# A change to a kernel

A Trainium2 kernel in raw Bass. Each change is traced through the code before it is run; then its result is given, and at the end why.

## The inputs

From the reference program:

~~~python
D_MODEL = 1024
BATCH = 1
SEQ = 2048
DEPTH = 1
CTX_LEN = 256
GRID_W = 64
CONV_WIDTH = 512
HGRN_WIDTH = 512
MIX_WIDTH = CONV_WIDTH + HGRN_WIDTH
HGRN_HEAD_DIM = 128
HGRN_HEADS = HGRN_WIDTH // HGRN_HEAD_DIM
CONV_K = 31
CONV_PAD = (CONV_K - 1) // 2
CHUNK = 64
N_EXPERTS = 16
EXPERT_FF = D_MODEL
CAPACITY_FACTOR = 2
N_MOD = 6
EPS = 1e-6
OFF_CONV_A = 0
OFF_CONV_B = OFF_CONV_A + CONV_WIDTH
OFF_Q = OFF_CONV_B + CONV_WIDTH
OFF_I = OFF_Q + HGRN_WIDTH
OFF_FF = OFF_I + HGRN_WIDTH
OFF_FB = OFF_FF + HGRN_WIDTH
OFF_G = OFF_FB + HGRN_WIDTH
IN_COLS = OFF_G + HGRN_WIDTH
kernel_name = 'hymba_conformer_hgrn2_ecmoe_dit'
_drawn_inputs = setup_inputs
def setup_inputs(seed: int = 0) -> dict:
    key = jax.random.key(seed)
    ks = jax.random.split(key, 21)
    f32 = jnp.float32
    def nrm(k, shape, scale):
        return jax.random.normal(k, shape, f32) * scale
    return {
        'x': nrm(ks[0], (BATCH, SEQ, D_MODEL), 1.0),
        'c': nrm(ks[1], (BATCH, D_MODEL), 1.0),
        'ctx': nrm(ks[2], (BATCH, CTX_LEN, D_MODEL), 1.0),
        'c_ctx': nrm(ks[3], (D_MODEL,), 1.0),
        'ada_w': nrm(ks[4], (DEPTH, D_MODEL, N_MOD * D_MODEL), D_MODEL ** -0.5),
        'ada_b': nrm(ks[5], (DEPTH, N_MOD * D_MODEL), 0.02),
        'norm1_g': 1.0 + nrm(ks[6], (DEPTH, D_MODEL), 0.02),
        'w_in': nrm(ks[7], (DEPTH, D_MODEL, IN_COLS), D_MODEL ** -0.5),
        'conv_taps': nrm(ks[8], (DEPTH, CONV_K, CONV_WIDTH), CONV_K ** -0.5),
        'conv_bias': nrm(ks[9], (DEPTH, CONV_WIDTH), 0.02),
        'conv_ln_g': 1.0 + nrm(ks[10], (DEPTH, CONV_WIDTH), 0.02),
        'conv_ln_b': nrm(ks[11], (DEPTH, CONV_WIDTH), 0.02),
        'hgrn_lb_logits': nrm(ks[12], (DEPTH + 1, 2, HGRN_WIDTH), 0.5),
        'hgrn_norm_g': 1.0 + nrm(ks[13], (DEPTH, HGRN_WIDTH), 0.02),
        'w_out': nrm(ks[14], (DEPTH, MIX_WIDTH, D_MODEL), MIX_WIDTH ** -0.5),
        'norm2_g': 1.0 + nrm(ks[15], (DEPTH, D_MODEL), 0.02),
        'router_w': nrm(ks[16], (DEPTH, D_MODEL, N_EXPERTS), D_MODEL ** -0.5),
        'w_gate': nrm(ks[17], (DEPTH, N_EXPERTS, D_MODEL, EXPERT_FF), D_MODEL ** -0.5),
        'w_up': nrm(ks[18], (DEPTH, N_EXPERTS, D_MODEL, EXPERT_FF), D_MODEL ** -0.5),
        'w_down': nrm(ks[19], (DEPTH, N_EXPERTS, EXPERT_FF, D_MODEL), EXPERT_FF ** -0.5),
        'final_g': 1.0 + nrm(ks[20], (D_MODEL,), 0.02),
    }
def setup_inputs(seed=0):
    import zlib
    import numpy as np
    out = dict(_drawn_inputs(seed))
    spreads = {}
    factors = {'ctx': 6.908,
     'c_ctx': 5.569,
     'norm1_g': 2.703,
     'conv_bias': 16.882,
     'conv_ln_g': 34.736,
     'conv_ln_b': 38.463,
     'hgrn_norm_g': 13.742,
     'final_g': 8.747,
     'norm2_g': 8.0}
    for name, (base, spread) in spreads.items():
        noise = np.random.default_rng([zlib.crc32(name.encode()), seed]).standard_normal(out[name].shape)
        drawn = base * np.exp(spread * noise) if base else spread * noise
        out[name] = __import__('jax').numpy.asarray(drawn.astype(out[name].dtype))
    for name, factor in factors.items():
        out[name] = (out[name] * factor).astype(out[name].dtype)
    return out
~~~

## The kernel

This version passes the check below. Parts that the changes do not touch are left out, as marked.

~~~python
from contextlib import ExitStack
import concourse.bass as bass
from concourse import mybir
F32 = mybir.dt.float32
BF16 = mybir.dt.bfloat16
I32 = mybir.dt.int32
U32 = mybir.dt.uint32
U16 = mybir.dt.uint16
ACT = mybir.ActivationFunctionType
ALU = mybir.AluOpType
AX = mybir.AxisListType
P = 128
D = 1024
KD = D // P
T = 2048
TC = 256
NT = T // P
SEG = 512
NSEG = T // SEG
CW = 512
NCT = CW // P
HEADS = 4
TAPS = 31
PAD = (TAPS - 1) // 2
GW = 64
GH = T // GW
CH = 32
NE = 16
CAP = 2 * T // NE
EPS = 1e-6
COL_A, COL_B, COL_Q, COL_I, COL_FF, COL_FB, COL_G = [512 * j for j in range(7)]
ROWW = D + NE
NOT_A_SLOT = 1000.0
class Mem:
    def __init__(self, nc, ctx, side=None):
        self.nc, self.ctx, self.side = nc, ctx, side
    def sb(self, name, shape, dt=F32):
        return self.ctx.enter_context(self.nc.sbuf_tensor(name, shape, dt, side=self.side))
    def ps(self, name, shape, dt=F32):
        return self.ctx.enter_context(self.nc.psum_tensor(name, shape, dt))
    def sem(self, name):
        return self.nc.alloc_semaphore(name)
    def sems(self, name, n):
        return [self.sem(f"{name}{i}") for i in range(n)]
def wait(engine, sem, value):
    if not (isinstance(value, int) and value <= 0):
        engine.wait_ge(sem, value)
def peeled(engine, n, one):
    one(0)
    with engine.Fori(1, n) as i:
        one(i)
def triple(nc, out, pairs, first=True, last=True):
    n = len(pairs)
    for k, (lh, ll, rh, rl) in enumerate(pairs):
        nc.tensor.matmul(out, lh, rh, start=(first and k == 0), stop=False)
        nc.tensor.matmul(out, lh, rl, start=False, stop=False)
        ins = nc.tensor.matmul(out, ll, rh, start=False, stop=(last and k == n - 1))
    return ins
def modulate_stage(nc, K, I, scr, CW_, GW_):
    NCH = 4
    FIRST = 4
    RING = 4
    with nc.cleanup_on_exit(), ExitStack() as ctx:
        m = Mem(nc, ctx)
        cc = m.sb("cc", [P, 2, KD])
        cth = m.sb("cth", [P, 2, KD])
        csil = m.sb("csil", [P, 2, KD])
        cmix = m.sb("cmix", [P, KD, CH])
        gsel = m.sb("gsel", [P, 2])
        gall = m.sb("gall", [P, P])
        big = m.sb("big", [P, NCH, KD, SEG])
        modrow = m.sb("modrow", [P, 2 * D])
        adab = modrow[0:1].rearrange("p (n e) -> p n e", e=SEG)
        modc = m.sb("modc", [P, 2 * KD, 2])
        junk = m.sb("junk", [P, D], BF16)
        ss = m.sb("ss", [P, 2 + NT])
        rstd = m.sb("rstd", [P, 2 + NT])
        hf = m.sb("hf", [P, 4, SEG])
        hflat = hf[:].rearrange("p a n -> p (a n)")
        n1b = m.sb("n1b", [P, D])[:]
        xg1 = CW_.u[:].rearrange("p a t -> p (a t)").rearrange("p (n d) -> p n d", d=D)
        xc = CW_.st[:, 2:4].rearrange("p a k n -> p a (k n)")
        rb = big[:, NCH - 1].rearrange("p k e -> p (k e)").bitcast(BF16).rearrange("p (r a d) -> p r a d", r=RING, a=2)
        pm = K["pab"]
        pt = [K["pout"][i // 2][:, i % 2] for i in range(4)]
        shift = K["pout"][0][:].rearrange("p a n -> p (a n)")
        scale = K["pout"][1][:].rearrange("p a n -> p (a n)")
        c_in, adab_in, ada_in, n1_in = m.sem("c_in"), m.sem("adab_in"), m.sems("ada_in", NCH), m.sem("n1_in")
        xc_in, xg_in, xt_in = m.sem("xc_in"), m.sem("xg_in"), m.sems("xt_in", NT - FIRST)
        par_in, par_ps, par_ok = m.sem("par_in"), m.sem("par_ps"), m.sem("par_ok")
        NTAP = NCT * TAPS
        norms = [(I["conv_bias"][0], 0, NCT), (I["conv_ln_g"][0], NCT, NCT), (I["conv_ln_b"][0], 2 * NCT, NCT),
                 (I["hgrn_norm_g"][0], 3 * NCT, HEADS)]
        NROW = 3 * NCT + 5 * HEADS
        c_th, c_sil, c_mix = m.sem("c_th"), m.sem("c_sil"), m.sem("c_mix")
        mod_ps, mod_sb, modc_ps, modc_sb, bc_ps = (m.sem("mod_ps"), m.sem("mod_sb"), m.sem("modc_ps"), m.sem("modc_sb"),
                                                   m.sem("bc_ps"))
        ss_ok, std_ok, rstd_ok, xn_ok = m.sem("ss_ok"), m.sem("std_ok"), m.sem("rstd_ok"), m.sem("xn_ok")
        tp_ps, hf_ok, hi_ok, lod_ok, lop_ok = (m.sem("tp_ps"), m.sem("hf_ok"), m.sem("hi_ok"), m.sem("lod_ok"),
                                               m.sem("lop_ok"))
        hc_ok, hr_ok, h_ok, hr_hi, hr_lo, tr_in = (m.sem("hc_ok"), m.sem("hr_ok"), m.sem("h_ok"), m.sem("hr_hi"),
                                                   m.sem("hr_lo"), m.sems("tr_in", RING))
        ada_v = I["ada_w"][0].rearrange("(p k) e -> p k e", k=KD)
        SQ = [("x", 0), ("x", 4), ("x", 6), ("x", 8), ("x", 10), ("x", 12), ("x", 14), ("c", 0)]
        LOW_DVE, LOW_POOL = (1, 3), (0, 2, 4, 5, 6, 7)
        def row_of(what, i):
            if what == "c":
                return xc[:, i, :]
            if i < FIRST:
                return xg1[:, i, :]
            return big[:, i // 4 - 1].rearrange("p k e -> p (k e)").rearrange("p (n d) -> p n d", d=D)[:, i % 4, :]
        def column(what, i):
            return i if what == "c" else 2 + i
        def set_done(what, i):
            return SQ.index((what, i)) + 1
        def wait_low(engine, k):
            if k in LOW_DVE:
                engine.wait_ge(lod_ok, LOW_DVE.index(k) + 1)
            else:
                engine.wait_ge(lop_ok, LOW_POOL.index(k) + 1)
        def low(engine, k, done):
            engine.tensor_tensor(K["hlo"][:, k, TC:TC + SEG], hf[:, k % 4, :], K["hhi"][:, k, TC:TC + SEG], ALU.subtract)\
                .then_inc(done, 1)
        def ctx_low(engine, k):
            engine.tensor_tensor(K["hlo"][:, k, 0:TC], hflat[:, k * TC:(k + 1) * TC], K["hhi"][:, k, 0:TC], ALU.subtract)
        with nc.Block() as block:
            @block.sync
            def _(sp):
                def load_tile(i):
                    sp.dma_start(row_of("x", i), I["x"][0, i * P:(i + 1) * P, :]).then_inc(xt_in[i - FIRST], 16)
                def turn(i):
                    r = i % RING
                    dst = slice(TC + i * P, TC + (i + 1) * P)
                    for part, (out, done) in enumerate((("hhi", hr_hi), ("hlo", hr_lo))):
                        sp.wait_ge(done, i - FIRST + 1)
                        sp.dma_start_transpose(K[out][:, :, dst], rb[:, r, part]).then_inc(tr_in[r], 16)
                sp.dma_start(xg1, I["x"][0, 0:FIRST * P, :].rearrange("(n p) d -> p n d", p=P)).then_inc(xg_in, 16)
                for n in range(NCH):
                    if n == NCH - 1:
                        for s in range(2):
                            CW_.load(sp, s)
                    sp.dma_start(big[:, n], ada_v[:, :, n * SEG:(n + 1) * SEG]).then_inc(ada_in[n], 16)
                sp.wait_ge(mod_ps, 1)
                for i in range(4, 8):
                    load_tile(i)
                sp.dma_start(xc, I["ctx"][0].rearrange("(n p) d -> p n d", p=P)).then_inc(xc_in, 16)
                sp.wait_ge(mod_ps, 2)
                for i in range(8, 12):
                    load_tile(i)
                sp.wait_ge(mod_ps, 3)
                for i in range(12, 14):
                    load_tile(i)
                for i in range(FIRST, NT):
                    turn(i)
                    if i < 6:
                        load_tile(i + 10)
                sp.wait_ge(tp_ps, 2 * KD)
                for s in range(2, 4):
                    CW_.load(sp, s)
                for r in range(RING):
                    sp.wait_ge(tr_in[r], 32 * (NT - FIRST) // RING)
            @block.gpsimd
            def _(pool):
                pool.dma_start(hf[0:TAPS, 0, 0:NCT * P], I["conv_taps"][0]).then_inc(par_in, 16)
                for src, r, n in norms:
                    pool.dma_start(hf[r:r + n, 1, 0:P], src.rearrange("(c p) -> c p", p=P)).then_inc(par_in, 16)
                r = 3 * NCT + HEADS
                pool.dma_start(hf[r:r + 4 * HEADS, 1, 0:P], I["hgrn_lb_logits"].rearrange("l d (h p) -> (l d h) p", p=P))\
                    .then_inc(par_in, 16)
                def column_low(k):
                    pool.wait_ge(hf_ok, k + 1)
                    pool.wait_ge(hi_ok, k + 1)
                    low(nc.gpsimd, k, lop_ok)
                def tile_low(i):
                    pool.wait_ge(hr_hi, i - FIRST + 1)
                    nc.gpsimd.tensor_tensor(rb[:, i % RING, 1], row_of("x", i), rb[:, i % RING, 0], ALU.subtract)\
                        .then_inc(hr_lo, 1)
                for w in range(2):
                    pool.wait_ge(CW_.loaded[w], 16)
                    nc.gpsimd.tensor_copy(CW_.first[:, 0, w], CW_.st[:, w]).then_inc(CW_.hi_ok, 1)
                    pool.wait_ge(CW_.hi_ok, w + 1)
                    CW_.low(nc.gpsimd, w, CW_.first[:, 0, w], CW_.first[:, 1, w])
                for k in LOW_POOL:
                    column_low(k)
                for i in range(FIRST, NT):
                    tile_low(i)
                for k in range(0, KD, 2):
                    pool.wait_ge(hf_ok, KD + k + 1)
                    pool.wait_ge(hc_ok, k + 1)
                    ctx_low(nc.gpsimd, k)
            @block.scalar
            def _(act):
                act.dma_start(cc[:, 0, :], I["c"].rearrange("a (p k) -> (a p) k", k=KD)).then_inc(c_in, 16)
                act.dma_start(cc[:, 1, :], I["c_ctx"].rearrange("(p k) -> p k", k=KD)).then_inc(c_in, 16)
                act.dma_start(adab, I["ada_b"][:, 0:NCH * SEG].rearrange("a (n e) -> a n e", e=SEG)).then_inc(adab_in, 16)
                act.dma_start(n1b, I["norm1_g"][0].partition_broadcast(P)).then_inc(n1_in, 16)
                act.wait_ge(c_in, 32)
                nc.scalar.activation(cth[:], cc[:], ACT.Tanh, scale=0.5).then_inc(c_th, 1)
                squares = [0]
                def square(what, i):
                    col = column(what, i)
                    if squares[0]:
                        act.wait_ge(ss_ok, squares[0])
                    nc.scalar.activation(junk[:], row_of(what, i), ACT.Square, accum_out=ss[:, col:col + 1]).then_inc(ss_ok, 1)
                    squares[0] += 1
                def roots(what, i, n):
                    col = column(what, i)
                    act.wait_ge(ss_ok, squares[0])
                    act.wait_ge(K["const_ok"], K["n_const"])
                    nc.scalar.activation(ss[:, col:col + n], ss[:, col:col + n], ACT.Sqrt, bias=K["eps"][:, 0:1],
                                         scale=1.0 / D).then_inc(std_ok, 1)
                def tile_square(i):
                    act.wait_ge(xt_in[i - FIRST], 16)
                    square("x", i)
                    if i % 2:
                        roots("x", i - 1, 2)
                def tile_high(i):
                    act.wait_ge(h_ok, i - FIRST + 1)
                    if i >= FIRST + RING:
                        act.wait_ge(tr_in[i % RING], 32 * ((i - FIRST) // RING))
                    nc.scalar.activation(rb[:, i % RING, 0], row_of("x", i), ACT.Copy).then_inc(hr_hi, 1)
                def columns_out(k):
                    act.wait_ge(tp_ps, k + 1)
                    act.wait_ge(modc_sb, 3 if k < 4 else 4)
                    if k >= 4:
                        wait_low(act, k - 4)
                    nc.scalar.activation(hf[:, k % 4, :], pm[k % 3][:], ACT.Identity, bias=modc[:, k, 0:1],
                                         scale=modc[:, KD + k, 0:1]).then_inc(hf_ok, 1)
                def ctx_out(k):
                    act.wait_ge(tp_ps, KD + k + 1)
                    if k == 0:
                        act.wait_ge(lod_ok, len(LOW_DVE))
                        act.wait_ge(lop_ok, len(LOW_POOL))
                    nc.scalar.activation(hflat[:, k * TC:(k + 1) * TC], pm[2 + k % 2][:, 0:TC], ACT.Identity,
                                         bias=modc[:, k, 1:2], scale=modc[:, KD + k, 1:2]).then_inc(hf_ok, 1)
                def conv_tanh(n):
                    act.wait_ge(CW_.ab_ps, n + 1)
                    nc.scalar.activation(CW_.th[:, n], K["pab"][2 * n + 1][:], ACT.Tanh, scale=0.5).then_inc(CW_.b_th, 1)
                act.wait_ge(xg_in, 16)
                for i in range(FIRST):
                    square("x", i)
                roots("x", 0, FIRST)
                for k in range(4):
                    columns_out(k)
                for i in range(4, 7):
                    tile_square(i)
                for k in range(4, KD):
                    columns_out(k)
                tile_square(7)
                for i in range(4, 9):
                    tile_high(i)
                    tile_square(i + 4)
                conv_tanh(0)
                tile_high(9)
                tile_square(13)
                tile_high(10)
                tile_square(14)
                tile_square(15)
                act.wait_ge(xc_in, 16)
                for i in range(2):
                    square("c", i)
                roots("c", 0, 2)
                for i in range(11, 14):
                    tile_high(i)
                conv_tanh(1)
                tile_high(14)
                tile_high(15)
                for k in range(KD):
                    ctx_out(k)
            @block.vector
            def _(dve):
                dve.wait_ge(c_th, 1)
                nc.vector.scalar_tensor_tensor(csil[:], cth[:], 1.0, cc[:], ALU.add, ALU.mult).then_inc(c_sil, 1)
                dve.wait_ge(c_sil, 1)
                nc.vector.tensor_scalar(K["sil"][:], csil[:, 0, :], 0.5, None, ALU.mult).then_inc(c_mix, 1)
                for s in range(2):
                    nc.vector.tensor_scalar(cmix[:, :, 16 * s:16 * s + 16],
                                            csil[:, s, :].unsqueeze(2).broadcast_to([P, KD, 16]), 0.5, None,
                                            ALU.mult).then_inc(c_mix, 1)
                dve.wait_ge(K["const_ok"], K["n_const"])
                nc.vector.tensor_reduce(gsel[:], K["ident"][:].rearrange("p (g s e) -> p s e g", g=4, s=2)[:, :, 0, :], AX.X, ALU.add)\
                    .then_inc(c_mix, 1)
                dve.wait_ge(c_mix, 4)
                nc.vector.tensor_scalar(gall[:], K["ones"][:], gsel[:, 0:1], None, ALU.mult).then_inc(c_mix, 1)
                dve.wait_ge(par_ps, 1)
                rows = pt[3][:, NTAP:NTAP + NROW]
                at = lambda r, n: rows[:, r:r + n]
                nc.vector.tensor_scalar(CW_.taps[:].rearrange("p c k -> p (c k)"), pt[3][:, 0:NTAP], 0.5, None, ALU.mult)\
                    .then_inc(par_ok, 1)
                nc.vector.tensor_copy(CW_.cb[:], at(0, NCT)).then_inc(par_ok, 1)
                nc.vector.tensor_scalar(CW_.lg[:].rearrange("p a c -> p (a c)"), at(NCT, 2 * NCT), 0.5, None, ALU.mult)\
                    .then_inc(par_ok, 1)
                lbd = GW_.lbd[:].rearrange("p d h -> p (d h)")
                nc.vector.tensor_copy(lbd, at(3 * NCT + HEADS, 2 * HEADS)).then_inc(par_ok, 1)
                nc.vector.tensor_scalar(GW_.ng[:], at(3 * NCT, HEADS), 0.5, None, ALU.mult).then_inc(GW_.lb_ok, 1)
                dve.wait_ge(par_ok, 4)
                nc.vector.tensor_tensor(lbd, lbd, at(3 * NCT + 3 * HEADS, 2 * HEADS), ALU.subtract).then_inc(GW_.lb_ok, 1)
                sets = [0]
                def inverse(what, i, n):
                    col = column(what, i)
                    dve.wait_ge(std_ok, set_done(what, i))
                    nc.vector.reciprocal(rstd[:, col:col + n], ss[:, col:col + n]).then_inc(rstd_ok, 1)
                    sets[0] += 1
                    dve.wait_ge(rstd_ok, sets[0])
# ... lines 305 to 321 left out
                def modulated(i):
# ... lines 323 to 325 left out
                    if i == FIRST:
                        dve.wait_ge(bc_ps, NCH)
                    nc.vector.scalar_tensor_tensor(row, row, rstd[:, col:col + 1], scale, ALU.mult, ALU.mult).then_inc(hr_ok, 1)
                    dve.wait_ge(hr_ok, i - FIRST + 1)
# ... lines 330 to 334 left out
                def column_high(k):
                    dve.wait_ge(hf_ok, k + 1)
                    nc.vector.tensor_scalar(K["hhi"][:, k, TC:TC + SEG], pm[k % 3][:], modc[:, KD + k, 0:1], modc[:, k, 0:1],
# ... lines 338 to 341 left out
                inverse("x", 0, FIRST)
                for i in range(FIRST):
# ... lines 344 to 354 left out
                for i in range(FIRST, 11):
# ... lines 356 to 364 left out
                for k in range(KD):
                    dve.wait_ge(hf_ok, KD + k + 1)
                    nc.vector.tensor_scalar(K["hhi"][:, k, 0:TC], pm[2 + k % 2][:, 0:TC], modc[:, KD + k, 1:2], modc[:, k, 1:2],
# ... lines 368 to 372 left out
            def _(pe):
# ... lines 374 to 404 left out
                def segment(n, ctx=False):
                    for ab in range(2):
                        for k in range(KD):
                            if ctx and ab == 1 and k % 2 == 0:
                                if k == 0:
                                    pe.wait_ge(CW_.u_ok, 2)
                                    pe.wait_ge(xn_ok, FIRST + 2)
                                context_columns(k)
                                context_columns(k + 1)
                            for part in range(3):
                                w = CW_.first[:, part // 2, ab, k, :]
                                x = K["hlo" if part == 1 else "hhi"][:, k, TC + n * SEG:TC + (n + 1) * SEG]
                                r = 3 * k + part
                                ins = nc.tensor.matmul(K["pab"][(2 * n + ab) % 4][:], w, x, start=(r == 0), stop=(r == 3 * KD - 1))
                    ins.then_inc(CW_.ab_ps, 1)
                def transposed(k):
                    if k == 0:
                        pe.wait_ge(xn_ok, FIRST)
# ... lines 423 to 427 left out
                    for j in range(FIRST):
# ... lines 429 to 455 left out
                for r in range(RING):
                    pe.wait_ge(tr_in[r], 32)
                segment(1)
                pe.wait_ge(CW_.u_ok, 1)
                for r in range(RING):
                    pe.wait_ge(tr_in[r], 64)
# ... lines 462 to 501 left out
def conv_stage(nc, K, I, scr, CW_, GW_):
# ... lines 503 to 522 left out
    with nc.cleanup_on_exit(), ExitStack() as ctx:
# ... lines 524 to 576 left out
        with nc.Block() as block:
            @block.sync
            def _(sp):
# ... lines 580 to 591 left out
                for n in range(NSEG):
                    for c in range(NCT):
# ... lines 594 to 597 left out
                        for part, buf in ((0, mh), (1, ml)):
                            dst = scr["mixed"][4 * n:4 * n + 4, :, part, c, :]
# ... lines 600 to 709 left out
            def _(dve):
# ... lines 711 to 727 left out
                for c in range(NCT):
# ... lines 729 to 734 left out
                    for k in range(TAPS):
                        off = k - PAD
                        if off == 0:
                            continue
# ... lines 739 to 843 left out
            def _(pe):
                def job(j):
# ... lines 846 to 848 left out
                    if what == "v":
                        pe.wait_ge(w_lo, 8)
                        tok = slice(r * P, (r + 1) * P)
                        last = triple(nc, bank[:].rearrange("p (h d) -> p h d", h=HEADS), [
                            (K["hhi"][:, k, tok], K["hlo"][:, k, tok], whi[:, 2:6, k, :], wlo[:, 2:6, k, :])
# ... lines 854 to 859 left out
                    else:
                        slab, n = (0 if what == "q" else HEADS) + r // NSEG, r % NSEG
                        pe.wait_ge(w_lo, 13 + slab)
                        w, t0 = SLAB[12 + slab][1], TC + n * SEG
                        last = triple(nc, bank[:], [
                            (high(w)[:, k, :], low(w)[:, k, :], K["hhi"][:, k, t0:t0 + SEG], K["hlo"][:, k, t0:t0 + SEG])
                            for k in range(KD)])
                    last.then_inc(job_ps, 1)
                for c in range(NCT):
                    pe.wait_ge(w_lo, (2, 4, 10, 12)[c])
                    for n in range(3 if c == 0 else 0, NSEG):
# ... lines 871 to 873 left out
                        t0 = TC + n * SEG
                        for s, bank in ((2 * c % 4, pa), (2 * c % 4 + 1, pb)):
                            last = triple(nc, bank[q % 2][:], [
                                (high(s)[:, k, :], low(s)[:, k, :], K["hhi"][:, k, t0:t0 + SEG],
# ... lines 878 to 904 left out
                triple(nc, pjob[2][:, 0:TC], [(GW_.hi[:, 0, k, :], GW_.lo[:, 0, k, :], K["hhi"][:, k, 0:TC],
                                               K["hlo"][:, k, 0:TC]) for k in range(KD)]).then_inc(GW_.pj_ps, 1)
def heads_stage(nc, K, I, scr, GW_):
# ... lines 908 to 914 left out
    CHAIN = sum((TC if s < 0 else SEG) // P for _, s in UNITS)
# ... lines 916 to 921 left out
    def tiles(i):
        return (TC if UNITS[i % NU][1] < 0 else SEG) // P
# ... lines 924 to 927 left out
    def tok0(i):
        return 0 if seg_of(i) < 0 else TC + SEG * seg_of(i)
# ... lines 930 to 956 left out
    with nc.cleanup_on_exit(), ExitStack() as ctx:
# ... lines 958 to 964 left out
        of = m.sb("of", [P, NSEG, SEG])
        v = m.sb("v", [P, TC // P + NT, P])
# ... lines 967 to 973 left out
        S = m.sb("S", [P, 2, 2, ST, P])
# ... lines 975 to 1011 left out
        lmh, lml = ([K["last_mx"][:, part, n * SEG:(n + 1) * SEG] for n in READ] for part in range(2))
# ... lines 1013 to 1038 left out
        with nc.Block() as block:
            @block.sync
            def _(sp):
# ... lines 1042 to 1045 left out
                def load(h):
# ... lines 1047 to 1049 left out
                    sp.dma_start(v[:, 0:TC // P, :], hv[:, 0:TC // P, :]).then_inc(vc_in, 16)
                    start = isinstance(h, int) and h == 0
                    for n, s in enumerate((0, 3, 1, 2) if start else READ):
# ... lines 1053 to 1055 left out
                        t0 = TC // P + s * (SEG // P)
# ... lines 1057 to 1061 left out
                def store(r, js):
                    for j in js:
                        wait(sp, hml_ok, r * NSEG + j + 1)
                        for part, buf in ((1, ml), (0, mh)):
                            n = READ[j]
                            dst = scr["mixed"][4 * n:4 * n + 4, :, part, bass.ds(r + NCT, 1), :]
# ... lines 1068 to 1459 left out
            def _(pe):
                def project(h, i, mm):
# ... lines 1462 to 1468 left out
                    x = K[("hhi", "hlo", "hhi")[mm % 3]][:, k, t0:t0 + n]
# ... lines 1470 to 1586 left out
def out_products(nc, K, p, c, ks, last_mx):
    cols = slice(c * SEG, (c + 1) * SEG)
    for k in range(KD)[ks]:
        hi, lo = (K["out_mx"][p][:, part, k, :] if k < KD - 1 else last_mx[:, part] for part in range(2))
# ... lines 1591 to 1595 left out
class Selection:
# ... lines 1597 to 1606 left out
        self.same = m.sb("same", [P, P], BF16)
        self.before = m.sb("before", [P, P], BF16)
# ... lines 1609 to 1618 left out
    def second_gate(self, nc, pe, K, part):
        for i in part:
# ... lines 1621 to 1641 left out
def outproj_stage(nc, K, I, scr, SEL):
    with nc.cleanup_on_exit(), ExitStack() as ctx:
# ... lines 1644 to 1681 left out
        rws_ok, tr_go, tr_in, prob_out = m.sem("orws"), m.sem("otr_go"), m.sems("otr_in", 2), SEL.prob_out
# ... lines 1683 to 1695 left out
        with nc.Block() as block:
            @block.sync
            def _(sp):
# ... lines 1699 to 1710 left out
                    sp.dma_start(tile_rows(scr["rows"], t)[:, 0:D], row32[:, p, 0:D]).then_inc(row_out[p], 16)
                def store_prob(t, p, n):
                    wait(sp, pr_ok[p], n + 1)
                    sp.dma_start(tile_rows(scr["rows"], t)[:, D:ROWW], row32[:, p, D:ROWW]).then_inc(prob_out[p], 16)
                def turn(p, n):
                    wait(sp, lt_ps[p], n)
                    for part, done in enumerate((hi_ok, lo_ok)):
# ... lines 1718 to 1720 left out
                        sp.dma_start_transpose(hT[:, p, part], row[:, p, part * D:(part + 1) * D]).then_inc(tr_in[p], 16)
# ... lines 1722 to 1753 left out
            def _(act):
# ... lines 1755 to 1766 left out
                def cast(p, n):
                    wait(act, h2_ok[p], n + 1)
                    wait(act, row_out[p], n * 16)
                    wait(act, tr_in[p], n * 32)
# ... lines 1771 to 1878 left out
            def _(pe):
# ... lines 1880 to 1903 left out
                def turned_logits(p, n):
                    if isinstance(n, int) and n == 0:
                        wait(pe, rws_ok, 2)
                    wait(pe, tr_in[p], n * 32 + 32)
# ... lines 1908 to 1993 left out
        pr, onesw, same, before = SEL.pr, SEL.onesw, SEL.same, SEL.before
# ... lines 1995 to 2185 left out
def moe_stage(nc, K, I, scr, EW, out):
    NB, NS, HALVES, HEAD_START = EW.NB, EW.NS, EW.HALVES, EW.HEAD_START
    wst, whi, wlo, w_in, w_hi, w_lo = EW.st, EW.hi, EW.lo, EW.loaded, EW.hi_ok, EW.lo_ok
    with nc.cleanup_on_exit(), ExitStack() as ctx:
        m = Mem(nc, ctx)
        rows32 = m.sb("mrows", [P, 2, ROWW], I32)
        rows = rows32[:].bitcast(BF16)
# ... lines 2193 to 2239 left out
        def experts(engine, prep, body, last=None):
# ... lines 2241 to 2243 left out
        with nc.Block() as block:
            @block.sync
            def _(sp):
                def turned(e):
# ... lines 2248 to 2250 left out
                    for part, x in enumerate((xhi, xlo)):
                        for s in range(2):
                            sp.dma_start_transpose(x[:, :, s * P:(s + 1) * P], rows[:, s, part * D:(part + 1) * D])\
                                .then_inc(xt_in, 16)
                def one(e):
                    first = isinstance(e, int) and e == 0
                    for b in range(NB):
                        if b < NS and first:
                            continue
# ... lines 2260 to 2525 left out
            def _(pe):
# ... lines 2527 to 2539 left out
                def turn(j):
                    wait(pe, got, 32)
                    for part in range(2):
                        wait(pe, tx_ok[part], j)
                        for k in range(4):
                            for s in range(2):
                                c = part * D + (4 * j + k) * P
                                last = nc.tensor.transpose(ptx[part][:, k, s * P:(s + 1) * P], rows[:, s, c:c + P],
                                                           K["identb"][:])
                        last.then_inc(tx_ps, 1)
                def body(e, nxt):
                    start = isinstance(e, int) and e == 0
                    if start:
                        for part in range(2):
                            wait(pe, tx_ok[part], 1)
                    else:
                        wait(pe, xt_in, e * 64)
                    for f in range(8):
# ... lines 2558 to 2565 left out
                        for part in range(2):
                            b = 2 * h + part
                            pairs = [(whi[:, b, k, jj * P:(jj + 1) * P], wlo[:, b, k, jj * P:(jj + 1) * P], xhi[:, k, :],
                                      xlo[:, k, :]) for k in range(KD)]
                            if start and f == 0 and part == 0:
# ... lines 2571 to 2574 left out
                            else:
                                last = triple(nc, pgu[f % 2][:, part, :], pairs)
# ... lines 2577 to 2599 left out
def build(nc, I, out, debug=False):
    kind = "ExternalOutput" if debug else "Internal"
    scr = {
# ... lines 2603 to 2605 left out
        "v": nc.dram_tensor("s_v", [HEADS, P, TC // P + NT, P], F32, kind=kind).ap(),
        "mixed": nc.dram_tensor("s_mixed", [NT, P, 2, KD, P], BF16, kind=kind).ap(),
        "rows": nc.dram_tensor("s_rows", [T, ROWW], I32, kind=kind).ap(),
        "y": nc.dram_tensor("s_y", [T, D], F32, kind=kind).ap(),
    }
    with ExitStack() as whole:
        m = Mem(nc, whole)
        selecting = ExitStack()
        K = {"ident": m.sb("ident", [P, P]), "identb": m.sb("identb", [P, P], BF16), "ones": m.sb("ones", [P, P]),
             "sil": m.sb("sil", [P, KD]), "mean_cw": m.sb("mean_cw", [P, P]), "mean_p": m.sb("mean_p", [P, P]), "eps": m.sb("eps", [P, 1]),
             "const_ok": m.sem("const_ok"), "n_const": 8,
             "iot": m.sb("iot", [P, P]), "pcol": m.sb("pcol", [P, 1]), "tcol": m.sb("tcol", [P, P // NE, 2])}
# ... lines 2618 to 2627 left out
        with ExitStack() as mixer:
            mm = Mem(nc, mixer)
            K["hhi"] = mm.sb("hhi", [P, KD, TC + T], BF16)
            K["hlo"] = mm.sb("hlo", [P, KD, TC + T], BF16)
# ... lines 2632 to 2639 left out
            flat = {t: K[t][:].rearrange("p k t -> p (k t)") for t in ("hhi", "hlo")}
            K["out_st"] = flat["hhi"][:, 0:2 * KD * D].bitcast(F32).rearrange("p (k n) -> p k n", k=KD)
            K["out_hi"] = flat["hlo"][:, 0:KD * D].rearrange("p (k n) -> p k n", k=KD)
            K["out_mx"] = [flat[t][:, 2 * KD * D:2 * KD * D + 2 * KD * P].rearrange("p (a c j) -> p a c j", a=2, c=KD)
                           for t in ("hhi", "hlo")]
# ... lines 2645 to 2647 left out
            SEL = Selection(Mem(nc, selecting, "right"))
# ... lines 2649 to 2675 left out
~~~

## The check

Each version is built for the chip and then run in the instruction-level simulator with its race detector on. The run must end, and the outputs must be finite and agree with the reference within bounds. A version can fail by a data race, a semaphore race, a deadlock, NaN or inf, wrong values, a read of memory that it has not written, or a refusal by the build. The simulator fills memory that was never written with NaN and refuses most reads of bytes that still belong to an earlier tile. The race detector takes semaphore waits and drains, with what follows from them, as order. Queue order serves between TensorE's matmuls and transposes, except in the row-tile case below; on another engine it does not order a compute instruction's write after an earlier compute instruction's read, whatever the distance. It also counts as data races, when nothing orders them, two engines on one PSUM bank and 32-partition quadrant, reads included; two matmuls from different row tiles of one tiling mode into one bank and quadrant; and two Pool instructions in which different Q7 cores both read or both write the same 16 partitions, the cores being counted from each operand's start partition. A wait on an engine's compute instruction covers its earlier compute instructions. Most reads of SBUF or PSUM bytes last written under another tensor's name are refused, padding included.

## Change 1, to the kernel above

~~~diff
--- before.py
+++ after.py
@@ -60,6 +60,7 @@
     NCH = 4
     FIRST = 4
     RING = 4
+    ACT_TURNS = range(9, 16)
     with nc.cleanup_on_exit(), ExitStack() as ctx:
         m = Mem(nc, ctx)
         cc = m.sb("cc", [P, 2, KD])
@@ -132,6 +133,8 @@
                     r = i % RING
                     dst = slice(TC + i * P, TC + (i + 1) * P)
                     for part, (out, done) in enumerate((("hhi", hr_hi), ("hlo", hr_lo))):
+                        if part == 0 and i in ACT_TURNS:
+                            continue
                         sp.wait_ge(done, i - FIRST + 1)
                         sp.dma_start_transpose(K[out][:, :, dst], rb[:, r, part]).then_inc(tr_in[r], 16)
                 sp.dma_start(xg1, I["x"][0, 0:FIRST * P, :].rearrange("(n p) d -> p n d", p=P)).then_inc(xg_in, 16)
@@ -219,6 +222,10 @@
                     if i >= FIRST + RING:
                         act.wait_ge(tr_in[i % RING], 32 * ((i - FIRST) // RING))
                     nc.scalar.activation(rb[:, i % RING, 0], row_of("x", i), ACT.Copy).then_inc(hr_hi, 1)
+                    if i in ACT_TURNS:
+                        act.wait_ge(hr_hi, i - FIRST + 1)
+                        act.dma_start_transpose(K["hhi"][:, :, TC + i * P:TC + (i + 1) * P], rb[:, i % RING, 0])\
+                            .then_inc(tr_in[i % RING], 16)
                 def columns_out(k):
                     act.wait_ge(tp_ps, k + 1)
                     act.wait_ge(modc_sb, 3 if k < 4 else 4)
~~~

### Trace

1. Hunks in order.
 - Hunk 1 adds the Python constant `ACT_TURNS = range(9, 16)`. It allocates nothing.
 - Hunk 2, in SP's `turn(i)`, skips part 0 for tiles 9..15. That drops SP's wait on `hr_hi` and its transpose of `rb[:, r, 0]` into `hhi`, along with its 16 on `tr_in[r]`.
 - Hunk 3, in `tile_high(i)` on ACT, adds for tiles 9..15 a wait on `hr_hi`, then the same transpose with 16 on `tr_in[i % RING]`.

2. Hunk 2: what did the dropped wait protect? For i=9, SP still runs `sp.wait_ge(done, i - FIRST + 1)` for part 1, that is `hr_lo >= 6`. Pool increments `hr_lo` only after `pool.wait_ge(hr_hi, i - FIRST + 1)`, so `hr_hi >= 6` still follows. The other SP items in the `turn` loop are `load_tile(i + 10)` for i=4 and 5, before any skipped part; they fill rows 14 and 15 in `big[:, 2]`, while `rb` is `big[:, 3]`. Nothing on SP loses an order it needed.

3. Hunk 3 operands: the source `rb[:, i % RING, 0]` is bf16 [128, 1024], and the destination `K["hhi"][:, :, TC + i*P : TC + (i+1)*P]` is [128, 8, 128] in SBUF. For i=15 the columns are 2176..2303, and `hhi` has TC + T = 2304. These are the operands SP used. The Trainium skill's DMA page allows the plain transpose from SP or ACT, 2-byte, SBUF destination. It is legal.

4. Does the DMA read `rb` before the activation has landed? ACT queue order would not be enough, but `act.wait_ge(hr_hi, i - FIRST + 1)` stands between. `hr_hi` is incremented only by the ACT copies, one per tile from tile 4: tile 9 makes it 6, tile 15 makes it 12. The wait values match (6, 12), so the bytes are there.

5. Count `tr_in` by slot.
 - Slot 0 has tiles 4, 8, 12; slot 1 has 5, 9, 13; slot 2 has 6, 10, 14; slot 3 has 7, 11, 15.
 - Each tile still gives 32: from SP alone for 4..8, and 16 from each queue for 9..15.
 - SP's closing wait is 32*12//4 = 96 per slot, the total. PE's waits at 32 and 64 match one and two tiles.

6. Can a different pair of increments meet a wait? Slot 1, tile 9: SP's low half and ACT's high half may land in either order, taking 32 to 48 to 64. No printed wait asks for 48. Could tile 13 add early? ACT writes tile 13 only after `act.wait_ge(tr_in[i % RING], 32 * ((i - FIRST) // RING))`, here 32*2 = 64. ACT's DMA comes after that; SP's low DMA needs `hr_lo >= 10`, which needs `hr_hi >= 10`, hence the same wait. So 64 means both halves of tiles 5 and 9. The first split tile, 9, is likewise behind `tr_in[1] >= 32`. The rounds stay separate although two queues feed one semaphore.

7. Slot reuse: tile 13's activation overwrites `rb[:, 1, 0]` while tile 9's ACT DMA might still be reading. The 64 includes that DMA's own 16, so it closes. Pool's write of `rb[:, 1, 1]` follows `hr_hi >= 10`, so SP's low DMA is finished too. Tile 12 on slot 0 follows 64 from tiles 4 and 8, and tile 15 on slot 3 follows tiles 7 and 11.

8. Readers of `hhi`: segment(1) reads columns for tiles 4..7, untouched by the change. After the second loop, `pe.wait_ge(tr_in[r], 64)` covers tiles 8..11, including ACT's DMAs for 9, 10 and 11. Tiles 12..15 are covered by SP's wait for 96 before the block ends. Lines 462 to 501 are left out; the printed ones show no earlier reader.

9. Cycle? ACT at tile 13 needs SP's low of 9, which needs Pool's low of 9, which needs `hr_hi >= 6`, already given. SP reaches turn(9) after turns 4..8, whose `hr_hi` came earlier. ACT's added wait is on its own preceding instruction. Neighbours such as `tile_square(13)` and `conv_tanh(1)` gain no dependency. It does not block.

10. Two transposing streams: SP's low transpose of tile 8 or 9 can be in flight with ACT's high transpose of tile 9; no wait separates them. The Trainium skill's DMA page says such streams can silently corrupt both destinations on silicon, so this is a real hardware hazard. In the check, the stated orders concern memory bytes, PSUM banks, Pool cores and semaphores. The two streams write different tensors and read different halves of `rb`, so no byte is shared. Whether the simulator models the crossbar clash is not shown; this remains open.

11. Forecast: bytes, counts and progress all close. The riskiest new access is ACT's DMA read of `rb[:, i % RING, 0]`, closed by `act.wait_ge(hr_hi, i - FIRST + 1)` before it and the 64 on `tr_in` after it. The remaining risk is the overlap of transpose streams, should the check model it. A pass is expected in the simulator, though the version is unsafe on a chip.

Verdict before the run: it passes the check (chance of passing: 69 in 100).

### Result

The version failed with a data race.

~~~text
RaceCondition: Serialization hazard (transpose DMA then transpose DMA): the earlier instruction completes at semaphore $162 >= 64 and engine Activation has only waited for $162 >= 32 when the current instruction issues; two descriptor streams (different issuing engines or SWDGE queues) may have crossbar transposes in flight at the same time. On trn2 both complete with status ok while whole source rows can land in the wrong columns of both destinations. Make that engine wait for the value the earlier instruction completes at, its full completion count: a smaller count, or waiting only until the earlier instruction has issued, is not enough.
Earlier instruction:
I-122 :  SP DmaTransposeAnt wait:S[hr_lo]>=5 out=[dt.bfloat16@hlo_set+1280:[[18432, 128], [2304, 8], [1, 128]]] in=[dt.bfloat16@big_set+25600:[[32768, 128], [1, 1024]]] tile_src_rows=16 tile_src_cols=128  update:S[tr_in0]+=16
Current instruction:
I-317 : ACT DmaTransposeAnt wait:S[hr_hi]>=6 out=[dt.bfloat16@hhi_set+1408:[[18432, 128], [2304, 8], [1, 128]]] in=[dt.bfloat16@big_set+26624:[[32768, 128], [1, 1024]]] tile_src_rows=16 tile_src_cols=128  update:S[tr_in1]+=16
~~~

## Trying a fix

Step 10 found this overlap: SP's low transpose of tile 8 completes at `tr_in[0]` 64, while ACT issues tile 9's high transpose having waited for only 32. Both directions need full-count waits, on every slot at tile 9 and at each later handover.

~~~diff
--- before.py
+++ after.py
@@ -137,4 +137,6 @@
                             continue
                         sp.wait_ge(done, i - FIRST + 1)
+                        if i in ACT_TURNS:
+                            sp.wait_ge(tr_in[r], 32 * ((i - FIRST) // RING) + 16)
                         sp.dma_start_transpose(K[out][:, :, dst], rb[:, r, part]).then_inc(tr_in[r], 16)
                 sp.dma_start(xg1, I["x"][0, 0:FIRST * P, :].rearrange("(n p) d -> p n d", p=P)).then_inc(xg_in, 16)
@@ -225,4 +227,6 @@
                     if i in ACT_TURNS:
                         act.wait_ge(hr_hi, i - FIRST + 1)
+                        for r in range(RING):
+                            act.wait_ge(tr_in[r], 32 * ((i - FIRST - r + RING - 1) // RING))
                         act.dma_start_transpose(K["hhi"][:, :, TC + i * P:TC + (i + 1) * P], rb[:, i % RING, 0])\
                             .then_inc(tr_in[i % RING], 16)
~~~

ACT waits for 64, 32, 32, 32 at tile 9 and then for each preceding tile's full count. SP's low half of tile 9 waits for 48, which only ACT's high half can complete, since its own 16 comes later. The handovers alternate to tile 15, and the closing 96 stays. The new cycle risk is small: SP and Pool need only high copies ACT has already issued. Left-out lines leave some doubt. Chance of passing: 91 in 100.

The patched version passed the check.

The run confirms that the patched version passes the check; it was not run on a chip. The patch cures the fault: every handover has a full-count wait in both directions. It gives up any overlap of high and low transposes for tiles 9 to 15 and holds ACT before each high one. The forecast's "SP and Pool need only high copies ACT has already issued" is false: SP's low half also needs ACT's high transpose of that tile.

## Why change 1 failed

Two streams of crossbar transposes issued from different engines may not be in flight together: the later one must first wait for the earlier one's full completion count. The message and the Trainium skill's DMA page both say so. Before the change SP issued all of `turn(i)`, so there was one stream. On a trn2 chip the failing version could end with status ok and whole source rows in the wrong columns of `hhi` and `hlo`.

The trace in hindsight. Step 10 reached the cause and then set it aside: "no wait separates them", yet "Whether the simulator models the crossbar clash is not shown; this remains open." It leaned on the orders stated for the check and on the bytes being disjoint. Its sentence "The two streams write different tensors" is also too wide: SP's high halves up to tile 8 write `hhi` as ACT's do, in other columns. Its list of SP's transposes that may be in flight is too short as well, since before tile 9 ACT has waited on slots 0 and 1 only, so those of tiles 6 and 7 are not waited for either; the patched version waits on all four slots.

Software has to make the serialization, so an unordered pair was a fault of the version however the bytes fell, and it should have carried the forecast. Step 11 instead weighed it as a remaining risk and forecast a pass.

Step 3 closed too soon: "It is legal" holds for one DMA from ACT, but the same page's warning about a second stream belonged there. The wait quoted in step 6 was placed for reuse of `rb`, and comparing its values with SP's totals would have shown the gap.

The counts in steps 5 to 8 recount correctly, and the closed byte orders are sound.

To carry over. When transposing DMAs come from more than one descriptor stream, as after a change that moves some `dma_start_transpose` calls to another issuing engine, check at each handover that the later transpose waits for the full completion count of the other stream's earlier ones; disjoint bytes and correct semaphore totals do not make two transposing streams safe.
